# A change to a kernel

A Trainium2 kernel in Tile for eight cores. Each change is traced through the code before it is run; then its result is given, and at the end why.

## The inputs

From the reference program:

~~~python
D_MODEL = 1024
BATCH = 1
SEQ = 1024
DEPTH = 2
ROPE_THETA = 10000.0
NORM_EPS = 1e-6
QBLK = 128
NEG = -1e30
A_HEADS = 6
A_HEAD_DIM = 64
A_CONFIGS = ((128, 1), (512, 4), (2048, 16))
B_HEADS = 6
B_NOPE = 64
B_ROPE = 32
B_V = 64
B_Q_LORA = 384
B_KV_LORA = 128
C_HEADS = 4
C_QK = 32
C_V = 2 * C_QK
C_SUBLN_EPS = 1e-5
A_WIDTH = A_HEADS * A_HEAD_DIM
B_WIDTH = B_HEADS * B_V
C_WIDTH = C_HEADS * C_V
MIX_WIDTH = A_WIDTH + B_WIDTH + C_WIDTH
IN_SPLITS = (A_WIDTH, A_WIDTH, A_WIDTH,
             B_Q_LORA, B_KV_LORA, B_ROPE,
             C_HEADS * 2 * C_QK, C_HEADS * 2 * C_QK, C_WIDTH)
IN_COLS = int(sum(IN_SPLITS))
D_FF = 4 * D_MODEL
kernel_name = "hybrid_dilated_mla_diffattn_block"
_drawn_inputs = setup_float32
def setup_float32(seed: int = 0) -> dict:
    key = jax.random.key(0)
    ks = jax.random.split(key, 16)
    def nrm(k, shape, fan):
        return jax.random.normal(k, shape, jnp.float32) * (fan ** -0.5)
    def gain(k, shape):
        return 1.0 + 0.02 * jax.random.normal(k, shape, jnp.float32)
    return {
        "x": jax.random.normal(ks[0], (BATCH, SEQ, D_MODEL), jnp.float32),
        "ln1_g": gain(ks[1], (DEPTH, D_MODEL)),
        "w_in": nrm(ks[2], (DEPTH, D_MODEL, IN_COLS), D_MODEL),
        "mla_q_norm_g": gain(ks[3], (DEPTH, B_Q_LORA)),
        "mla_w_uq": nrm(ks[4], (DEPTH, B_Q_LORA, B_HEADS * (B_NOPE + B_ROPE)), B_Q_LORA),
        "mla_kv_norm_g": gain(ks[5], (DEPTH, B_KV_LORA)),
        "mla_w_ukv": nrm(ks[6], (DEPTH, B_KV_LORA, B_HEADS * (B_NOPE + B_V)), B_KV_LORA),
        "diff_lambda": 0.1 * jax.random.normal(ks[7], (DEPTH, 4, C_QK), jnp.float32),
        "diff_subln_g": gain(ks[8], (DEPTH, C_V)),
        "w_o": nrm(ks[9], (DEPTH, MIX_WIDTH, D_MODEL), MIX_WIDTH),
        "ln2_g": gain(ks[10], (DEPTH, D_MODEL)),
        "w_up": nrm(ks[11], (DEPTH, D_MODEL, D_FF), D_MODEL),
        "w_down": nrm(ks[12], (DEPTH, D_FF, D_MODEL), D_FF),
        "final_g": gain(ks[13], (D_MODEL,)),
    }
def setup_float32(seed=0):
    import zlib
    import numpy as np
    out = dict(_drawn_inputs(seed))
    spreads = {}
    factors = {'ln1_g': 3.273,
     'mla_q_norm_g': 8.0,
     'mla_kv_norm_g': 8.0,
     'diff_subln_g': 5.413,
     'final_g': 2.725}
    for name, (base, spread) in spreads.items():
        noise = np.random.default_rng([zlib.crc32(name.encode()), seed]).standard_normal(out[name].shape)
        drawn = base * np.exp(spread * noise) if base else spread * noise
        out[name] = jnp.asarray(drawn.astype(out[name].dtype))
    for name, factor in factors.items():
        out[name] = (out[name] * factor).astype(out[name].dtype)
    return out
def setup_inputs():
    return {k: jnp.asarray(v).astype(jnp.bfloat16) for k, v in setup_float32(0).items()}
~~~

## The kernel

This version passes the check below. Parts that the changes do not touch are left out, as marked.

~~~python
import math
from contextlib import ExitStack
import ml_dtypes
import numpy as np
import concourse.bass as bass
from concourse import mybir
BF = mybir.dt.bfloat16
F32 = mybir.dt.float32
F16 = mybir.dt.float16
ACT = mybir.ActivationFunctionType
ALU = mybir.AluOpType
AX = mybir.AxisListType
ENG = mybir.EngineType
# ... lines 14 to 25 left out
def rope_table():
    def tab(dim):
# ... lines 28 to 31 left out
        return np.concatenate([c, c, -s, s], axis=1)
    t = np.concatenate([tab(64), tab(32)], axis=1).astype(np.float32)
# ... lines 34 to 53 left out
def kernel(tc, ins, outs):
    nc = tc.nc
    out = outs[0]
    V, S, G, T = nc.vector, nc.scalar, nc.gpsimd, nc.tensor
    rope_d = nc.inline_tensor(rope_table(), name="rope_tab")
    mask_d = nc.inline_tensor(mask_table(), name="mask_tab")
    eye = np.eye(128, dtype=np.float32)
    cst = np.concatenate([eye, -eye, np.ones((128, 128), np.float32)], axis=1)
    cst_d = nc.inline_tensor(cst.astype(ml_dtypes.bfloat16), name="const_bf")
# ... lines 63 to 69 stand in the diff
        pp = es.enter_context(tc.sbuf_pool(name="pp", bufs=4))
        psum = es.enter_context(tc.psum_pool(name="psum", bufs=1))
        PS = psum.tile([128, 8, 512], F32, name="PS")
        nbank = [0]
        def bank_at(b):
            return PS[:, b, :]
        def bank():
# ... lines 77 to 83 stand in the diff
        xb = work.tile([128, 1024], BF, name="xb", tag="xb")
        nc.sync.dma_start(
            out=xb[:],
            in_=ins["x"].rearrange("b (i r) d -> (b r) i d", r=8)[bass.ds(pid, 1), :, :].rearrange("a i d -> (a i) d"),
        )
        def load_row(ap, n, name, eng=None, tag=None):
# ... lines 90 to 99 stand in the diff
        cc_ = const.tile([128, 4], F32, name="cc_")
        for i, v in enumerate((EPS, EPS_C, math.log(1.0 - (0.8 - 0.6 * math.exp(-0.0))), math.log(1.0 - (0.8 - 0.6 * math.exp(-0.3))))):
            G.memset(cc_[:, i : i + 1], v)
        qTA = const.tile([128, 6, 128], F16, name="qTA")
        qTC = const.tile([128, 8, 128], F16, name="qTC")
        qTR = const.tile([128, 6, 128], F16, name="qTR")
        ptb = [const.tile([128, 8, 128], BF, name=f"pt{i}") for i in range(4)]
        G.memset(qTA[:], 0.0)
        G.memset(qTC[:], 0.0)
# ... lines 109 to 114 stand in the diff
            S.activation(a[:], ms, ACT.Ln, bias=bias)
            r = work.tile([128, n], F32, name=name)
            if post is None:
                S.activation(r[:], a[:], ACT.Exp, scale=-0.5)
            else:
                S.activation(r[:], a[:], ACT.Exp, scale=-0.5, bias=post)
            return r
        def split(src, hi, lo):
            S.copy(hi, src)
            if lo is not None:
                V.tensor_tensor(out=lo, in0=src, in1=hi, op=ALU.subtract)
        PIECES = ((0, 512), (512, 256), (768, 256))
        class Norm:
            def __init__(self, g):
                self.g = g
                self.ss = work.tile([128, 3], F32, name="ss")
                self.xg = work.tile([128, 1024], F32, name="xg")
            def sq(self, i, src):
                c0, n = PIECES[i]
                junk = work.tile([128, 512], BF, name="junk")
                S.activation(junk[:, 0:n], src[:, c0 : c0 + n], ACT.Square, scale=1024 ** -0.5, accum_out=self.ss[:, i : i + 1])
# ... lines 136 to 141 stand in the diff
                self.r = rstd_from(self.ss[:, 2:3], b[:], "rx")
            def out(self, dst, c0, n, on_act):
                s_ = slice(c0, c0 + n)
                if on_act:
                    S.activation(dst, self.xg[:, s_], ACT.Copy, scale=self.r[:])
                else:
                    V.tensor_scalar(out=dst, in0=self.xg[:, s_], scalar1=self.r[:], scalar2=None, op0=ALU.mult)
        def add_norm(g, accs):
            nm = Norm(g)
            for i, (c0, n) in enumerate(PIECES):
                a = accs[c0 // 512][:, c0 % 512 : c0 % 512 + n]
                V.tensor_tensor(out=x[:, c0 : c0 + n], in0=a, in1=x[:, c0 : c0 + n], op=ALU.add)
                nm.sq(i, x)
                if i == 0:
                    nm.gain(0, x)
            nm.stats()
            nm.gain(1, x)
            nm.gain(2, x)
            return nm
        def norm_transpose(nm, h_, hT_, act_only=False):
            for q in range(4):
                nm.out(h_[:, 256 * q : 256 * q + 256], 256 * q, 256, on_act=(act_only or q % 2 == 0))
            for q in range(4):
                ps = transpose_ps(h_, 2 * q, 2)
                evac(hT_[:, 2 * q : 2 * q + 2, :], ps[:, 0:256].rearrange("p (a b) -> p a b", b=128))
        alt = [0]
        def evac(o, i):
            alt[0] += 1
            if alt[0] % 2:
# ... lines 171 to 178 stand in the diff
        def transpose_to(dst, src, n, g=4):
            for t in range(0, n, g):
# ... lines 181 to 189 stand in the diff
                r = slice(rows * a, rows * a + rows)
                evac(dst[r, a :: per, :], v[r, 0:cnt, :])
        def do_rope(dst, src, H, half, cos, sin):
            n = 2 * half
            t1 = work.tile([128, H, n], F32, name="rt1", tag="rt1", bufs=2)
            t2 = work.tile([128, H, n], F32, name="rt2", tag="rt2", bufs=2)
            V.tensor_tensor(out=t1[:], in0=src, in1=cos.unsqueeze(1).to_broadcast([128, H, n]), op=ALU.mult)
            for a in range(2):
                sb_ = sin[:, a * half : (a + 1) * half].unsqueeze(1).to_broadcast([128, H, half])
                V.tensor_tensor(out=t2[:, :, a * half : (a + 1) * half], in0=src[:, :, (1 - a) * half : (2 - a) * half], in1=sb_, op=ALU.mult)
            V.tensor_tensor(out=dst, in0=t1[:], in1=t2[:], op=ALU.add)
        cos64, sin64 = rope[:, 0:64], rope[:, 64:128]
        cos32, sin32 = rope[:, 128:160], rope[:, 160:192]
        def wload(src, n, k=8):
            t = ring.tile([128, 4352], BF, name="wt", tag="wt")
# ... lines 205 to 216 stand in the diff
            copy(out=k2[:, t].rearrange("p j (R c) -> p j R c", c=16), in_=src[:, t])
        def act_copy(out, in_):
            S.copy(out, in_)
        class Map:
            def __init__(self, score, mask_full, scale, vrhs, vn, fin, before=None):
                self.score, self.mask_full, self.scale = score, mask_full, scale
                self.vrhs, self.vn, self.fin, self.before = vrhs, vn, fin, before
            def pair(self, p):
                return self.ps[:, PAIR_OFF[p] : PAIR_OFF[p] + 2 * PAIR_W[p]].rearrange("p (b w) -> p b w", b=2)
            def place(self, n):
                s = n % 4
                self.pt = ptb[s]
                self.ps = PS[:, 2 * s : 2 * s + 2, :].rearrange("p a b -> p (a b)")
            def scores(self, js, prs, m0, m1):
# ... lines 231 to 233 left out
                if self.mask_full:
                    T.matmul(ps[:, m0:m1], lhsT=e16[:], rhs=msk[:, m0:m1], start=False, stop=True, skip_group_check=True)
                else:
                    for p in prs:
                        T.matmul(self.pair(p)[:, :, 0:32], lhsT=e16[:], rhs=msk[:, SW : SW + 64].rearrange("p (b w) -> p b w", b=2), start=False, stop=True, skip_group_check=True)
# ... lines 239 to 242 left out
            def copy0(self):
                self.t2 = pp.tile([128, 2, 128], BF, name="t2")
                S.copy(self.t2[:], self.pair(0))
            def mx_op(self, p):
                V.tensor_tensor(out=self.t2[:, :, 32 * p :], in0=self.pair(p), in1=self.t2[:, :, 32 * p :], op=ALU.max)
            def mx_last(self):
                self.tm = pp.tile([128, 128], BF, name="tm")
                V.tensor_tensor(out=self.tm[:], in0=self.t2[:, 0, :], in1=self.t2[:, 1, :], op=ALU.max)
            def flip(self):
                T.matmul(self.ps[:, 640:768], lhsT=self.tm[:], rhs=ident, start=False, stop=True, skip_group_check=True)
# ... lines 253 to 255 left out
            def diag(self):
                self.dg = pp.tile([128, 128], BF, name="dg")
                V.tensor_scalar(out=self.dg[:], in0=nident, scalar1=self.mx[:], scalar2=None, op0=ALU.mult)
            def bias(self):
                for p in (0, 1, 3, 2):
                    r = self.dg[:, 32 * p :].unsqueeze(1).to_broadcast([128, 2, PAIR_W[p]])
                    T.matmul(self.pair(p), lhsT=ones, rhs=r, start=False, stop=True, skip_group_check=True)
            def exp(self):
                for p in (0, 1, 3, 2):
                    S.activation(self.pt[:, 2 * p : 2 * p + 2, 32 * p :], self.pair(p), ACT.Exp, scale=self.scale)
            def recip(self):
                self.rs = pp.tile([128, 1], F32, name="rs")
                V.reciprocal(out=self.rs[:], in_=self.o[:, self.vn - 1 : self.vn])
            def pv(self):
                self.o = self.ps[:, 768 : 768 + self.vn]
                for i, j in enumerate(BLK_ORDER):
                    T.matmul(self.o, lhsT=self.pt[:, j, :], rhs=self.vrhs(j), start=False, stop=(i == 7), skip_group_check=True)
        def run_maps(maps, hooks):
            n = len(maps)
            def at(k):
                return maps[k] if 0 <= k < n else None
            for k in range(n + 4):
                m0, m1, m2, m3, m4 = (at(k - d) for d in range(5))
                if m1:
                    m1.mx_op(1)
                if m0:
                    m0.place(k)
                    m0.s0()
                if m2:
                    m2.reduce()
                if m1:
                    m1.mx_op(3)
                if m2:
                    m2.diag()
                if m4:
# ... lines 291 to 303 stand in the diff
                    m1.flip()
                if m0:
                    m0.s1()
                if m3:
                    m3.pv()
                for f in hooks.get(k, []):
# ... lines 310 to 356 stand in the diff
            def proj_low(ps, w, c0, n):
                for k in range(8):
                    T.matmul(ps, lhsT=hTl[:, k, :], rhs=w[:, k, c0 : c0 + n], start=False, stop=(k == 7), skip_group_check=True)
            def heads(ap, d):
                return ap.rearrange("p (h d) -> p h d", d=d)
            nk = 3 if fine else 2
# ... lines 363 to 365 left out
            kC = work.tile([128, 256], F16, name="kC")
            qC = work.tile([128, 256], F16, name="qC")
            mkA = work.tile([128, 3, 128], F16, name="mkA")
            mvA = work.tile([128, 6, 65], F16, name="mvA")
            mkB = work.tile([128, 3, 128], F16, name="mkB")
            mvB = work.tile([128, 130], F16, name="mvB")
            mkC = work.tile([128, 2, 128], F16, name="mkC")
            mvC = work.tile([128, 4, 65], F16, name="mvC")
            akA = act.tile([128, 8, 384], F16, name="akA", tag="akA")
            avA = act.tile([128, 8, 390], F16, name="avA", tag="avA")
            akB = act.tile([128, 8, 128 * nk], F16, name="akB", tag="akB")
            avB = act.tile([128, 8, 130], F16, name="avB", tag="avB")
            akC = act.tile([128, 8, 256], F16, name="akC")
            avC = act.tile([128, 8, 260], F16, name="avC")
            G.memset(mvA[:, :, 64:65], 1.0)
            G.memset(mvB[:, 128:130], 1.0)
            G.memset(mvC[:, :, 64:65], 1.0)
            G.memset(kB[:, 160:256], 0.0)
            qR = work.tile([128, 256], F16, name="qR")
            G.memset(qR[:, 192:256], 0.0)
            do_rope(heads(kA[:], 64), heads(proj(wka, 0, 384), 64), 6, 32, cos64, sin64)
            psk = proj(wb, 384, 160)
            psq = proj(wb, 0, 384)
            if fine:
                V.scalar_tensor_tensor(out=hl[:], in0=nm.xg[:], scalar=nm.r[:], in1=h[:], op0=ALU.mult, op1=ALU.subtract)
# ... lines 391 to 397 stand in the diff
                proj_low(psq, wb, 0, 384)
            junk2 = work.tile([128, 384], BF, name="junk2")
            ssb = work.tile([128, 2], F32, name="ssb")
            S.activation(junk2[:, 0:128], psk[:, 0:128], ACT.Square, scale=128 ** -0.5, accum_out=ssb[:, 0:1])
            S.activation(junk2[:], psq, ACT.Square, scale=384 ** -0.5, accum_out=ssb[:, 1:2])
            rr = rstd_from(ssb[:], cc_[:, 0:1], "rkv")
            rkv, rq = rr[:, 0:1], rr[:, 1:2]
            psqa = proj(wqa, 0, 384)
            do_rope(kB[:, 128:160].unsqueeze(1), psk[:, 128:160].unsqueeze(1), 1, 16, cos32, sin32)
            cqn = work.tile([128, 384], F16, name="cqn")
            cqT = [work.tile([128, 3, 128], F16, name="cqT")]
            if fine:
                ckf = work.tile([128, 128], F32, name="ckf")
                V.scalar_tensor_tensor(out=ckf[:], in0=psk[:, 0:128], scalar=rkv, in1=gkv[:], op0=ALU.mult, op1=ALU.mult)
                split(ckf[:], kB[:, 0:128], kB[:, 256:384])
                cqf = work.tile([128, 384], F32, name="cqf", tag="rt1", bufs=2)
                V.scalar_tensor_tensor(out=cqf[:], in0=psq, scalar=rq, in1=gq[:], op0=ALU.mult, op1=ALU.mult)
                cql = work.tile([128, 384], F16, name="cql")
                split(cqf[:], cqn[:], cql[:])
                cqT.append(work.tile([128, 3, 128], F16, name="cqTl"))
            else:
# ... lines 419 to 432 stand in the diff
            S.copy(wqn[:].rearrange("p k (h d) -> p k h d", d=64), wuqh[:, :, :, 0:64])
            wkn = work.tile([128, 3, 128], BF, name="wkn")
            S.copy(wkn[:].rearrange("p t (a d) -> p (t a) d", d=64), wukv[:].rearrange("p (h d) -> p h d", d=128)[:, :, 0:64])
            psR = bank()
# ... lines 437 to 447 stand in the diff
                    for k in range(3):
                        T.matmul(ps[:, 128 * t : 128 * t + 128], lhsT=wqn[:, k, 128 * t : 128 * t + 128], rhs=cqT[a][:, k, :], start=(k + a == 0), stop=(k == 2 and a == lows[-1]))
            qnT = [work.tile([128, 3, 128], F16, name=f"qnT{a}") for a in lows]
# ... lines 451 to 457 stand in the diff
                    T.matmul(ps[0:32, 128 * (hh - t0) : 128 * (hh - t0) + 128], lhsT=qR[:, 32 * hh : 32 * hh + 32], rhs=ident, start=True, stop=True)
                S.copy(qTR[0:32, t0:t1, :], heads(ps[0:32, 0 : 128 * (t1 - t0)], 128))
            qaT = [act.tile([128, 2, 3, 128], F16, name=f"qaT{a}") for a in lows]
            for par in range(2):
                ps = bank()
                b = 64 * par
                for t in range(3):
                    for a in lows:
# ... lines 466 to 481 stand in the diff
                def score(ps, j, c0, w, off):
                    T.matmul(ps[:, off : off + w], lhsT=k2A[:, hh // 2, j, :], rhs=qTA[:, hh, c0:], start=(j in (0, 4)), stop=False, skip_group_check=True)
                def fin(pv, rs):
                    S.activation(mixed[:, 64 * hh : 64 * hh + 64], pv[:, 0:64], ACT.Copy, scale=rs[:])
                return Map(score, True, 0.125, lambda j: avA[:, j, 65 * hh : 65 * hh + 65], 65, fin)
            def map_C(m):
                hh = m // 2
                def score(ps, j, c0, w, off):
                    T.matmul(ps[:, off : off + w], lhsT=k2C[:, m // 4, j, :], rhs=qTC[:, m, c0:], start=(j in (0, 4)), stop=False, skip_group_check=True)
                def fin(pv, rs):
                    S.activation(oC[:, m % 2, hh, :], pv[:, 0:64], ACT.Copy, scale=rs[:])
                return Map(score, False, 32 ** -0.5, lambda j: avC[:, j, 65 * hh : 65 * hh + 65], 65, fin)
            def map_B(hh):
                def score(ps, j, c0, w, off):
                    o = ps[:, off : off + w]
                    q = [qaT[a][:, hh % 2, hh // 2, c0:] for a in lows]
                    T.matmul(o, lhsT=k2B[:, 0, j, :], rhs=q[0], start=(j in (0, 4)), stop=False, skip_group_check=True)
                    T.matmul(o, lhsT=k2B[:, 1, j, :], rhs=qTR[:, hh, c0:], start=False, stop=False, skip_group_check=True)
                    if fine:
                        T.matmul(o, lhsT=k2B[:, 0, j, :], rhs=q[1], start=False, stop=False, skip_group_check=True)
                        T.matmul(o, lhsT=k2B[:, 2, j, :], rhs=q[0], start=False, stop=False, skip_group_check=True)
                def fin(pv, rs):
                    S.activation(olat[:, 128 * hh : 128 * hh + 128], pv[:, 0:128], ACT.Copy, scale=rs[:])
# ... lines 505 to 538 stand in the diff
            def tr(dst, src, tiles, b):
                ps = bank_at(b)
                for u, t in enumerate(tiles):
                    T.matmul(ps[:, 128 * u : 128 * u + 128], lhsT=src[:, 128 * t : 128 * t + 128], rhs=ident, start=True, stop=True)
                u = 0
                while u < len(tiles):
                    v = u
                    while v + 1 < len(tiles) and tiles[v + 1] == tiles[v] + 1:
                        v += 1
                    evac(dst[:, tiles[u] : tiles[v] + 1, :], ps[:, 128 * u : 128 * v + 128].rearrange("p (a b) -> p a b", b=128))
# ... lines 549 to 555 stand in the diff
            def d_21():
                tr(olT, olat, (4, 5), 2)
                ps = bank_at(3)
                for hh in range(6):
                    T.matmul(ps[:, 64 * hh : 64 * hh + 64], lhsT=olT[:, hh, :], rhs=wukv[:, 128 * hh + 64 : 128 * hh + 128], start=True, stop=True)
                S.copy(mixed[:, 384:768], ps[:, 0:384])
            def d_22():
# ... lines 563 to 583 stand in the diff
                for f in range(4):
                    for k in range(8):
                        T.matmul(ps[:, 128 * f : 128 * f + 128], lhsT=wu[c][:, k, 128 * f : 128 * f + 128], rhs=h2T[:, k, :], start=(k == 0), stop=(k == 7))
                ru = work.tile([128, 512], F16, name="ru", bufs=2)
                S.activation(ru[:], ps, ACT.Relu)
                V.tensor_tensor(out=uT[:, 4 * c : 4 * c + 4, :].rearrange("p a b -> p (a b)"), in0=ru[:], in1=ru[:], op=ALU.mult)
# ... lines 590 to 606 stand in the diff
            for c in range(4):
                inc = cc.remote_dma_broadcast_einops(evs[c][:], ys[c], remote_sem=cc.sems[c], repeat="R p f -> S p R f")
            for c in range(4):
                cc.wait_inc(cc.sems[c], inc, acquire=[evs[c][:]])
        ov = out.rearrange("b (i r) d -> (b i) r d", r=8)
        for c in range(4):
            nc.sync.dma_start(out=ov[:, :, 256 * c : 256 * c + 256], in_=evs[c][:])
~~~

## The check

Each version is built for the chip and then run in the instruction-level simulator with its race detector on. The run must end, and the outputs must be finite and agree with the reference within bounds. A version can fail by a data race, a semaphore race, a deadlock, NaN or inf, wrong values, a read of memory that it has not written, or a refusal by the build. The simulator fills memory that was never written with NaN and refuses most reads of bytes that still belong to an earlier tile. Tile gives a tile its slot at its first write; tiles of one tag take their slots in the order in which the code first writes them, while other ready work may be reordered; a deadlock over slots is found when the kernel is built.

## Change 1, to the kernel above

~~~diff
--- before.py
+++ after.py
@@ -63,7 +63,7 @@
     eye16_d = nc.inline_tensor(eye.astype(np.float16), name="eye_f16")
     with ExitStack() as es:
         const = es.enter_context(tc.sbuf_pool(name="const", bufs=1))
-        ring = es.enter_context(tc.sbuf_pool(name="ring", bufs=8))
+        ring = es.enter_context(tc.sbuf_pool(name="ring", bufs=9))
         lw = es.enter_context(tc.sbuf_pool(name="lw", bufs=1))
         act = es.enter_context(tc.sbuf_pool(name="act", bufs=1))
         work = es.enter_context(tc.sbuf_pool(name="work", bufs=1))
@@ -77,7 +77,7 @@
             b = nbank[0] % 8
             nbank[0] += 1
             return bank_at(b)
-        es.enter_context(tc.manual_schedule(engines={ENG.PE, ENG.Activation, ENG.DVE, ENG.SP}))
+        es.enter_context(tc.manual_schedule(engines={ENG.PE, ENG.Activation, ENG.DVE, ENG.SP, ENG.Pool}))
         S.preload_act_table_set("natural_log_exp_and_others")
         pid = nc.sync.partition_id()
         x = act.tile([128, 1024], F32, name="x")
@@ -90,10 +90,18 @@
             t = work.tile([128, n], BF, name=name, tag=tag or name)
             (eng or nc.sync).dma_start(out=t[:], in_=ap.partition_broadcast(128))
             return t
-        g1 = load_row(ins["ln1_g"][0], 1024, "g1", S)
+        def load_g(ap):
+            t = work.tile([1, 1024], BF, name="g", tag="g")
+            nc.sync.dma_start(out=t[:], in_=ap.unsqueeze(0))
+            return t
+        def spread_g(g, b):
+            for c in range(2):
+                T.matmul(bank_at(b + c), lhsT=ones[0:1, :], rhs=g[:, 512 * c : 512 * c + 512], start=True, stop=True)
+            return PS[:, b : b + 2, :].rearrange("p a b -> p (a b)")
         cb = const.tile([128, 384], BF, name="cb")
         S.dma_start(out=cb[:], in_=cst_d[:, :])
         ident, nident, ones = cb[:, 0:128], cb[:, 128:256], cb[:, 256:384]
+        g1 = load_g(ins["ln1_g"][0])
         rope = const.tile([128, 192], F32, name="rope")
         e16 = const.tile([128, 128], F16, name="e16")
         msk = const.tile([128, SW + 64], F16, name="msk")
@@ -109,6 +117,7 @@
         G.memset(qTR[:], 0.0)
         for t in ptb:
             G.memset(t[:], 0.0)
+        G.tensor_copy(out=x[:], in_=xb[:])
         def rstd_from(ms, bias, name, post=None):
             n = ms.shape[1]
             a = work.tile([128, n], F32, name=name + "l")
@@ -136,6 +145,10 @@
             def gain(self, i, src):
                 c0, n = PIECES[i]
                 V.tensor_tensor(out=self.xg[:, c0 : c0 + n], in0=src[:, c0 : c0 + n], in1=self.g[:, c0 : c0 + n], op=ALU.mult)
+            def whole(self, src):
+                junk = work.tile([128, 1024], BF, name="junk0", tag="h", bufs=2)
+                S.activation(junk[:], src, ACT.Square, scale=1024 ** -0.5, accum_out=self.ss[:, 2:3])
+                self.r = rstd_from(self.ss[:, 2:3], cc_[:, 0:1], "rx")
             def stats(self):
                 b = work.tile([128, 1], F32, name="ssb0")
                 V.tensor_scalar(out=b[:], in0=self.ss[:, 0:1], scalar1=self.ss[:, 1:2], scalar2=EPS, op0=ALU.add, op1=ALU.add)
@@ -171,8 +184,8 @@
                 S.copy(o, i)
             else:
                 V.tensor_copy(out=o, in_=i)
-        def transpose_ps(src, t0, m):
-            ps = bank()
+        def transpose_ps(src, t0, m, b=None):
+            ps = bank() if b is None else bank_at(b)
             for u in range(m):
                 T.matmul(ps[:, 128 * u : 128 * u + 128], lhsT=src[:, 128 * (t0 + u) : 128 * (t0 + u) + 128], rhs=ident, start=True, stop=True)
             return ps
@@ -181,9 +194,9 @@
                 m = min(g, n - t)
                 ps = transpose_ps(src, t, m)
                 evac(dst[:, t : t + m, :], ps[:, 0 : 128 * m].rearrange("p (a b) -> p a b", b=128))
-        def transpose_scatter(dst, src, n, rows, heads):
+        def transpose_scatter(dst, src, n, rows, heads, b=None):
             per = 128 // rows
-            ps = transpose_ps(src, 0, n)
+            ps = transpose_ps(src, 0, n, b)
             v = ps[:, 0 : 128 * n].rearrange("p (a b) -> p a b", b=128)
             for a in range(per):
                 cnt = (heads - a + per - 1) // per
@@ -205,12 +218,14 @@
             v = t[:, 0 : k * n].rearrange("p (k n) -> p k n", k=k)
             nc.sync.dma_start(out=v, in_=src.rearrange("(k p) n -> p k n", p=128))
             return v
-        def gather(mine_k, mine_v, all_k, all_v):
+        def gather(mine_k, mine_v, all_k, all_v, after=None):
             with tc.collective(replica_groups=GROUPS, shared_outs=[all_k[:], all_v[:]], sems=1) as cc:
                 inc = cc.remote_dma_broadcast_einops(all_k[:], mine_k[:], remote_sem=cc.sems[0], repeat="R p f -> S p R f")
                 inc += cc.remote_dma_broadcast_einops(
                     all_v[:], mine_v[:], remote_sem=cc.sems[0], repeat="R (j c) f -> S (R c) j f", sizes={"c": 16}
                 )
+                if after:
+                    after()
                 cc.wait_inc(cc.sems[0], inc, acquire=[all_k[:], all_v[:]])
         def permute_k(k2, all_k, n, t, copy):
             src = all_k[:].rearrange("p R (t j c) -> p t j R c", t=n, c=16)
@@ -291,13 +306,13 @@
                     m4.recip()
                 if m2:
                     m2.bias()
-                if m0:
-                    m0.copy0()
                 if m1:
                     m1.mx_op(2)
                     m1.mx_last()
                 if m4:
                     m4.fin(m4.o, m4.rs)
+                if m0:
+                    m0.copy0()
                 if m2:
                     m2.exp()
                 if m1:
@@ -310,47 +325,42 @@
                     f()
         for l in range(2):
             fine = l == 0
+            st = {} if l == 0 else {"g1": gp}
             lam_init = 0.8 - 0.6 * math.exp(-0.3 * l)
             w_in = ins["w_in"][l]
-            small = S if l == 0 else nc.sync
-            if l == 1:
-                g1 = load_row(ins["ln1_g"][1], 1024, "g1")
             wka = wload(w_in[:, 384:768], 384)
             if l == 0:
                 nc.sync.dma_start(out=rope[:], in_=rope_d[bass.ds(pid, 1), :, :].rearrange("a i d -> (a i) d"))
+            wva = wload(w_in[:, 768:1152], 384)
             wb = wload(w_in[:, 1152:1696], 544)
-            wva = wload(w_in[:, 768:1152], 384)
-            gq = load_row(ins["mla_q_norm_g"][l], 384, "gq", small)
-            gkv = load_row(ins["mla_kv_norm_g"][l], 128, "gkv", small)
-            gsub = load_row(ins["diff_subln_g"][l], 64, "gsub", small)
-            lp = load_row(ins["diff_lambda"][l].rearrange("a b -> (a b)"), 128, "lp", small)
             wqa = wload(w_in[:, 0:384], 384)
+            gq = load_row(ins["mla_q_norm_g"][l], 384, "gq")
+            gkv = load_row(ins["mla_kv_norm_g"][l], 128, "gkv")
             wuq = lw.tile([128, 3, 576], BF, name="wuq")
             nc.sync.dma_start(out=wuq[:], in_=ins["mla_w_uq"][l].rearrange("(k p) n -> p k n", p=128))
-            wc = wload(w_in[:, 1952:2464], 512)
             wukv = lw.tile([128, 768], BF, name="wukv")
             nc.sync.dma_start(out=wukv[:], in_=ins["mla_w_ukv"][l])
-            wqc = wload(w_in[:, 1696:1952], 256)
-            if l == 0:
-                nc.sync.dma_start(out=msk[:], in_=mask_d[bass.ds(pid, 1), :, :].rearrange("a i d -> (a i) d"))
-                S.dma_start(out=e16[:], in_=eye16_d[:, :])
-            g2 = load_row(ins["ln2_g"][l], 1024, "g2", tag="g2")
+            gate = work.tile([128, 2, 16], F16, name="gate")
+            gated = work.tile([1, 2, 16], F16, name="gated")
+            def hold(i):
+                G.memset(gate[:, i], 0.0)
+                nc.sync.dma_start(out=gated[:, i], in_=gate[0:1, i])
             h = work.tile([128, 1024], F16, name="h", tag="h", bufs=2)
             hT = act.tile([128, 8, 128], F16, name="hT", tag="hT")
             if l == 0:
-                nm = Norm(g1)
+                gp = spread_g(g1, 6)
+                nm = Norm(gp)
+                nm.whole(xb[:])
                 for i in range(3):
-                    nm.sq(i, xb)
                     nm.gain(i, xb)
-                nm.stats()
             else:
-                nm = add_norm(g1, acc)
-            norm_transpose(nm, h, hT, fine)
+                nm = add_norm(st["g1"], acc)
+            norm_transpose(nm, h, hT)
             if fine:
-                hl = work.tile([128, 1024], F16, name="hl", tag="h", bufs=2)
-                hTl = act.tile([128, 8, 128], F16, name="hTl", tag="uT")
-            def proj(w, c0, n):
-                ps = bank()[:, 0:n]
+                hl = work.tile([128, 1024], F16, name="hl", tag="xb")
+                hTl = act.tile([128, 8, 128], F16, name="hTl", tag="hT2")
+            def proj(w, c0, n, b=None):
+                ps = (bank() if b is None else bank_at(b))[:, 0:n]
                 for k in range(8):
                     T.matmul(ps, lhsT=hT[:, k, :], rhs=w[:, k, c0 : c0 + n], start=(k == 0), stop=(k == 7))
                 return ps
@@ -391,7 +401,15 @@
             ps = proj(wva, 0, 384)
             transpose_to(mkA, kA, 3)
             S.copy(mvA[:, :, 0:64], heads(ps, 64))
-            gather(mkA[:].rearrange("p t f -> p (t f)"), mvA[:].rearrange("p h d -> p (h d)"), akA, avA)
+            gather(mkA[:].rearrange("p t f -> p (t f)"), mvA[:].rearrange("p h d -> p (h d)"), akA, avA, lambda: hold(0))
+            wc = wload(w_in[:, 1952:2464], 512)
+            if l == 0:
+                nc.sync.dma_start(out=e16[:], in_=eye16_d[:, :])
+                nc.sync.dma_start(out=msk[:], in_=mask_d[bass.ds(pid, 1), :, :].rearrange("a i d -> (a i) d"))
+            wqc = wload(w_in[:, 1696:1952], 256)
+            gsub = load_row(ins["diff_subln_g"][l], 64, "gsub")
+            lp = load_row(ins["diff_lambda"][l].rearrange("a b -> (a b)"), 128, "lp")
+            g2 = load_g(ins["ln2_g"][l])
             if fine:
                 transpose_to(hTl, hl, 8)
                 proj_low(psk, wb, 384, 160)
@@ -419,14 +437,11 @@
                 V.scalar_tensor_tensor(out=kB[:, 0:128], in0=psk[:, 0:128], scalar=rkv, in1=gkv[:], op0=ALU.mult, op1=ALU.mult)
                 V.scalar_tensor_tensor(out=cqn[:], in0=psq, scalar=rq, in1=gq[:], op0=ALU.mult, op1=ALU.mult)
             S.copy(mvB[:, 0:128], kB[:, 0:128])
-            psc = proj(wc, 0, 512)
             transpose_to(mkB, kB, nk)
             gather(mkB[:, 0:nk, :].rearrange("p t f -> p (t f)"), mvB, akB, avB)
             transpose_to(cqT[0], cqn, 3)
             if fine:
                 transpose_to(cqT[1], cql, 3)
-            do_rope(heads(kC[:], 32), heads(psc[:, 0:256], 32), 8, 16, cos32, sin32)
-            S.copy(mvC[:, :, 0:64], heads(psc[:, 256:512], 64))
             lows = range(len(cqT))
             wuqh = wuq[:].rearrange("p k (h d) -> p k h d", d=96)
             wqn = work.tile([128, 3, 384], BF, name="wqn")
@@ -437,11 +452,8 @@
             for a in lows:
                 for k in range(3):
                     T.matmul(heads(psR[:, 0:192], 32), lhsT=cqT[a][:, k, :], rhs=wuqh[:, k, :, 64:96], start=(k + a == 0), stop=(k == 2 and a == lows[-1]))
-            psqc = proj(wqc, 0, 256)
             do_rope(heads(qA[:], 64), heads(psqa, 64), 6, 32, cos64, sin64)
             do_rope(heads(qR[:, 0:192], 32), heads(psR[:, 0:192], 32), 6, 16, cos32, sin32)
-            transpose_to(mkC, kC, 2)
-            gather(mkC[:].rearrange("p t f -> p (t f)"), mvC[:].rearrange("p h d -> p (h d)"), akC, avC)
             ps = bank()
             for t in range(3):
                 for a in lows:
@@ -451,7 +463,6 @@
             split(heads(ps[:, 0:384], 128), qnT[0][:], qnT[1][:] if fine else None)
             wkT = work.tile([128, 3, 128], BF, name="wkT")
             transpose_to(wkT, wkn[:].rearrange("p a b -> p (a b)"), 3)
-            do_rope(heads(qC[:], 32), heads(psqc, 32), 8, 16, cos32, sin32)
             for t0, t1 in ((0, 4), (4, 6)):
                 ps = bank()
                 for hh in range(t0, t1):
@@ -466,16 +477,10 @@
                         T.matmul(ps[:, 128 * t : 128 * t + 128], lhsT=wkT[b : b + 64, t, :], rhs=qnT[a][b : b + 64, t, :], start=(a == 0), stop=(a == lows[-1]))
                 split(heads(ps[:, 0:384], 128), qaT[0][:, par], qaT[1][:, par] if fine else None)
             transpose_scatter(qTA, qA, 3, 64, 6)
-            transpose_scatter(qTC, qC, 2, 32, 8)
-            gate = work.tile([1, 16], F16, name="gate")
-            nc.sync.dma_start(out=gate[:], in_=avC[0:1, 0, 0:16])
-            wo = [wload(ins["w_o"][l][:, 512 * c : 512 * c + 512], 512) for c in range(2)]
-            wu = [wload(ins["w_up"][l][:, 512 * c : 512 * c + 512], 512) for c in range(8)]
-            wd = [wload(ins["w_down"][l][512 * c : 512 * c + 512, :], 1024, k=4) for c in range(8)]
             mixed = act.tile([128, 1024], F16, name="mixed")
             oC = work.tile([128, 2, 4, 64], F32, name="oC")
             olat = work.tile([128, 768], F16, name="olat")
-            k2A = act.tile([128, 3, 8, 128], F16, name="k2A")
+            k2A = act.tile([128, 3, 8, 128], F16, name="k2A", tag="k2A")
             k2C = act.tile([128, 2, 8, 128], F16, name="k2C")
             k2B = act.tile([128, nk, 8, 128], F16, name="k2B", tag="k2B")
             def map_A(hh):
@@ -505,34 +510,53 @@
                 return Map(score, False, 96 ** -0.5, lambda j: avB[:, j, 0:129], 129, fin)
             permute_k(k2A, akA, 3, 0, V.tensor_copy)
             permute_k(k2A, akA, 3, 1, act_copy)
-            for t in range(2):
-                permute_k(k2C, akC, 2, t, G.tensor_copy)
-            for t in range(nk):
-                permute_k(k2B, akB, nk, t, G.tensor_copy)
-            permute_k(k2A, akA, 3, 2, G.tensor_copy)
+            def c_proj():
+                st["psc"] = proj(wc, 0, 512, 6)
+                st["psqc"] = proj(wqc, 0, 256, 7)
+                do_rope(heads(kC[:], 32), heads(st["psc"][:, 0:256], 32), 8, 16, cos32, sin32)
+                S.copy(mvC[:, :, 0:64], heads(st["psc"][:, 256:512], 64))
+            def c_keys():
+                tr(mkC, kC, (0, 1), 5)
+                gather(mkC[:].rearrange("p t f -> p (t f)"), mvC[:].rearrange("p h d -> p (h d)"), akC, avC, lambda: hold(1))
+                st["wo"] = [wload(ins["w_o"][l][:, 512 * c : 512 * c + 512], 512) for c in range(2)]
+                st["wu"] = [wload(ins["w_up"][l][:, 512 * c : 512 * c + 512], 512) for c in range(8)]
+                st["wd"] = [wload(ins["w_down"][l][512 * c : 512 * c + 512, :], 1024, k=4) for c in range(8)]
+                do_rope(heads(qC[:], 32), heads(st["psqc"], 32), 8, 16, cos32, sin32)
+                permute_k(k2B, akB, nk, 0, G.tensor_copy)
+                permute_k(k2B, akB, nk, 1, G.tensor_copy)
+                if fine:
+                    permute_k(k2B, akB, nk, 2, V.tensor_copy)
+                for t in range(2):
+                    permute_k(k2C, akC, 2, t, G.tensor_copy)
+                permute_k(k2A, akA, 3, 2, G.tensor_copy)
+            def c_queries():
+                transpose_scatter(qTC, qC, 2, 32, 8, 6)
             def lam_1():
                 lpv = lp[:].rearrange("p (a b d) -> p a b d", a=2, b=2)
                 lpr = work.tile([128, 2, 32], F32, name="lpr")
                 V.tensor_tensor(out=lpr[:], in0=lpv[:, :, 0, :], in1=lpv[:, :, 1, :], op=ALU.mult)
-                lsum = work.tile([128, 2], F32, name="lsum")
-                V.tensor_reduce(out=lsum[:], in_=lpr[:], axis=AX.X, op=ALU.add)
-                lex = work.tile([128, 2], F32, name="lex")
-                S.activation(lex[:], lsum[:], ACT.Exp)
-                nlam = work.tile([128, 1], F32, name="nlam")
-                V.tensor_scalar(out=nlam[:], in0=lex[:, 1:2], scalar1=lex[:, 0:1], scalar2=-lam_init, op0=ALU.subtract, op1=ALU.add)
-                return nlam
-            st = {}
+                st["lpr"] = lpr
+            def lam_2():
+                st["lsum"] = work.tile([128, 2], F32, name="lsum")
+                V.tensor_reduce(out=st["lsum"][:], in_=st["lpr"][:], axis=AX.X, op=ALU.add)
+            def lam_3():
+                st["lex"] = work.tile([128, 2], F32, name="lex")
+                S.activation(st["lex"][:], st["lsum"][:], ACT.Exp)
+            def lam_4():
+                st["nlam"] = work.tile([128, 1], F32, name="nlam")
+                V.tensor_scalar(out=st["nlam"][:], in0=st["lex"][:, 1:2], scalar1=st["lex"][:, 0:1], scalar2=-lam_init, op0=ALU.subtract, op1=ALU.add)
             def c_1():
-                nlam = lam_1()
-                V.scalar_tensor_tensor(out=oC[:, 0], in0=oC[:, 1], scalar=nlam[:], in1=oC[:, 0], op0=ALU.mult, op1=ALU.add)
+                V.scalar_tensor_tensor(out=oC[:, 0], in0=oC[:, 1], scalar=st["nlam"][:], in1=oC[:, 0], op0=ALU.mult, op1=ALU.add)
             def c_2():
                 sqC = work.tile([128, 4, 64], F32, name="sqC")
                 V.scalar_tensor_tensor(out=sqC[:], in0=oC[:, 0], scalar=1.0 / 64, in1=oC[:, 0], op0=ALU.mult, op1=ALU.mult)
-                ssC = work.tile([128, 4], F32, name="ssC")
-                V.tensor_reduce(out=ssC[:], in_=sqC[:], axis=AX.X, op=ALU.add)
-                st["rC"] = rstd_from(ssC[:], cc_[:, 1:2], "rC", post=cc_[:, 2 + l : 3 + l])
+                st["ssC"] = work.tile([128, 4], F32, name="ssC")
+                V.tensor_reduce(out=st["ssC"][:], in_=sqC[:], axis=AX.X, op=ALU.add)
             def c_3():
+                st["rC"] = rstd_from(st["ssC"][:], cc_[:, 1:2], "rC", post=cc_[:, 2 + l : 3 + l])
+            def c_4():
                 V.tensor_tensor(out=oC[:, 1], in0=oC[:, 0], in1=st["rC"][:].unsqueeze(2).to_broadcast([128, 4, 64]), op=ALU.mult)
+            def c_5():
                 V.tensor_tensor(out=heads(mixed[:, 768:1024], 64), in0=oC[:, 1], in1=gsub[:].unsqueeze(1).to_broadcast([128, 4, 64]), op=ALU.mult)
             mT = act.tile([128, 8, 128], F16, name="mT", tag="hT2")
             olT = work.tile([128, 6, 128], F16, name="olT")
@@ -549,7 +573,7 @@
                     u = v + 1
             def w_o(ks, c):
                 for k in ks:
-                    T.matmul(bank_at(4 + c), lhsT=mT[:, k, :], rhs=wo[c][:, k, :], start=(k == 0), stop=(k == 2))
+                    T.matmul(bank_at(4 + c), lhsT=mT[:, k, :], rhs=st["wo"][c][:, k, :], start=(k == 0), stop=(k == 2 + c))
             def d_20():
                 tr(mT, mixed, (0, 1, 6, 7), 0)
                 tr(olT, olat, (0, 1, 2, 3), 1)
@@ -563,21 +587,24 @@
                 w_o((0, 1, 6, 7), 0)
                 tr(mT, mixed, (3, 4, 5), 0)
                 w_o((0, 1, 6, 7), 1)
+                st["g2"] = spread_g(g2, 6)
                 tr(mT, mixed, (2,), 1)
                 w_o((3, 4, 5), 0)
-                w_o((3, 4, 5), 1)
                 w_o((2,), 0)
-                w_o((2,), 1)
-            maps = [map_A(hh) for hh in range(4)] + [map_C(m) for m in range(8)] + [map_B(hh) for hh in range(6)] + [map_A(hh) for hh in (4, 5)]
-            run_maps(maps, {16: [c_1], 17: [c_2], 18: [c_3], 21: [d_20], 22: [d_21], 23: [d_22]})
-            if l == 0:
-                V.tensor_copy(out=x[:], in_=xb[:])
-            nm = add_norm(g2, [bank_at(4), bank_at(5)])
+                w_o((2, 4, 5, 3), 1)
+                st["g1"] = load_g(ins["ln1_g"][1] if l == 0 else ins["final_g"][:])
+            maps = [map_A(hh) for hh in range(4)] + [map_B(hh) for hh in range(2)] + [map_C(m) for m in range(8)] + [map_B(hh) for hh in range(2, 6)] + [map_A(hh) for hh in (4, 5)]
+            run_maps(
+                maps,
+                {0: [c_proj], 1: [c_keys], 2: [c_queries], 6: [lam_1], 7: [lam_2], 8: [lam_3], 9: [lam_4], 17: [c_1], 18: [c_2], 19: [c_3], 20: [c_4], 21: [c_5, d_20], 22: [d_21], 23: [d_22]},
+            )
+            wu, wd = st["wu"], st["wd"]
+            nm = add_norm(st["g2"], [bank_at(4), bank_at(5)])
             h2 = work.tile([128, 1024], F16, name="h2", tag="h", bufs=2)
             h2T = act.tile([128, 8, 128], F16, name="h2T", tag="hT")
-            nbank[0] = 6
+            nbank[0] = 0
             norm_transpose(nm, h2, h2T)
-            uT = act.tile([128, 32, 128], BF, name="uT", tag="uT")
+            uT = act.tile([128, 32, 128], BF, name="uT", tag="akA")
             acc = [bank_at(6), bank_at(7)]
             for c in range(8):
                 ps = bank_at(c % 6)
@@ -590,17 +617,18 @@
             def down(f, c):
                 T.matmul(acc[c], lhsT=uT[:, f, :], rhs=wd[f // 4][:, f % 4, 512 * c : 512 * c + 512], start=(f == 0), stop=(f == 31))
             for f in range(24):
+                if f == 12:
+                    gp = spread_g(st["g1"], 0)
                 for c in range(2):
                     down(f, c)
             for c in range(2):
                 for f in range(24, 32):
                     down(f, c)
-            nbank[0] = 0
-        gf = load_row(ins["final_g"][:], 1024, "gf", tag="g2")
-        nm = add_norm(gf, acc)
+            nbank[0] = 2
+        nm = add_norm(gp, acc)
         yt = work.tile([128, 4, 256], BF, name="y", tag="h", bufs=2)
         ys = [yt[:, c, :] for c in range(4)]
-        evs = [act.tile([128, 8, 256], BF, name=f"ev{c}", tag=t) for c, t in enumerate(("akA", "avA", "uT", "akB"))]
+        evs = [act.tile([128, 8, 256], BF, name=f"ev{c}", tag=t) for c, t in enumerate(("akA", "avA", "k2A", "akB"))]
         for c in range(4):
             nm.out(ys[c], 256 * c, 256, on_act=(c % 2 == 0))
         with tc.collective(replica_groups=GROUPS, shared_outs=[e[:] for e in evs], sems=4) as cc:
~~~

### Trace

1. The diff, hunk by hunk:
- Ring 8 to 9 slots; Pool joins the manually ordered engines.
- `load_g`/`spread_g`: gains become a [1,1024] row (tag `g`) spread by K=1 matmuls into two PSUM banks.
- `G.tensor_copy(x, xb)` moves early onto Pool.
- `whole`: one Square with junk on tag `h`, `ss[:, 2:3]`, EPS from `cc_`.
- `transpose_ps`, `transpose_scatter`, `proj` take a bank; `gather` takes `after`.
- `copy0` moves below `fin`.
- Load order changes; `gate`/`gated`/`hold` added; `hl` goes to tag `xb`, `hTl` to `hT2`.
- Family C work moves to hooks 0 to 2; k2B/k2C/k2A copies to hook 1; lambda and subln are split.
- `w_o` stop flags, map order, `uT` on tag `akA`, ev2 on tag `k2A`, `gp`, `nbank` resets.

2. Gains. `lhsT=ones[0:1, :]` is [1,128], `rhs` is [1,512], both bf16 on partition 0, and each output is one full bank. `cb` is loaded before use. `gain` has `in0` in SBUF and `in1` in PSUM; the Trainium skill's PSUM page allows VectorE only one PSUM tensor input, and this is one. In `add_norm`, the add reads acc from PSUM and x from SBUF: also one.

3. `whole`: scale 1024^-0.5 makes the accumulated sum the mean, and `cc_[:, 0:1]` holds EPS by an earlier `G.memset`. Only column 2 of `ss` is written and only column 2 is read. Junk takes slot 0 of tag `h`, `h` slot 1, `h2` slot 0 again once junk is released. No unwritten byte is read.

4. `x`: is it written under that name before its first read? The Pool copy comes after the xb load in code; the first reader is the mid-layer `add_norm`. `hl` takes the xb slot only after the Pool copy, the Square and the gains, none of which depends on `hl`. bf16 to fp32 between SBUF tiles is legal on Pool.

5. Rotating banks, layer 0 from 0: gp sits in 6, 7. Transposes 0-3, wka 4, psk 5, psq 6 (gains are already read in code order), wva 7, mkA 0, hTl 1-2, psqa 3, mkB 4, cqT 5 and 6 (psk, psq consumed), psR 7, qn 0, wkT 1, qTR 2-3 (psqa roped before), par 4-5, qTA 6. Layer 1 from 2: transposes 2-5, wka 6, psk 7, psq 0, wva 1, mkA 2, psqa 3, mkB 4, cqT 5, psR 6, qn 7, wkT 0, qTR 1-2, par 3-4, qTA 5. Every reuse follows the last read, and Tile orders the same-bank pairs.

6. Hooks against map slots. At k=0, `c_proj` writes banks 6, 7 while map 0 holds 0, 1. At k=1, `tr(..., 5)` uses bank 5 while maps 0, 1 hold 0-3; the qC rope reads bank 7. At k=2, the scatter uses bank 6 while map 2 holds 4, 5. Map 3 takes 6, 7 at k=3. `tr` is defined before `run_maps` calls the hooks. No bank is taken from live data.

7. Are keys ready? Maps 4, 5 are B and start at k=4, after the k2B copies of hook 1. C maps are 6 to 13; k2C comes at hook 1, qTC at hook 2. A maps 0-3 use `hh // 2` of 0 and 1, filled before; A4, A5 are maps 18, 19 and use index 2, filled at hook 1.

8. End of the maps. C's last map 13 finishes at k=17, above hook `c_1`. `c_5` precedes `d_20` at 21. B heads 4, 5 (maps 16, 17) finish at 20 and 21, before `d_21` at 22. Map 19 finishes at 23, before `d_22`. Banks 0, 1 (map 16, done at 20), 2, 3 (map 17, done at 21), 4, 5 (map 18, done at 22) and 6, 7 (map 19, done at 23) are free when reused. `w_o` for c=0 ends with k=2, for c=1 with 3, matching `stop=(k == 2 + c)`; both start with 0.

9. `copy0` later: does `fin` or `s1` disturb pair 0? `copy0` reads columns from `PAIR_OFF[0]`, `fin` only reads columns from 768, and `s1` is still later. `mx_op(1)` runs at the next k. The body of `s0` is left out, but its place relative to `recip` and `fin` is unchanged.

10. Can the SP queue lock on ring slots? Indices per layer: wka 0, wva 1, wb 2, wqa 3, wc 4, wqc 5, wo 6-7, wu 8-15, wd 16-23. With nine slots wu7 (15) waits for wo0 and wd0 for wo1, both released at k=23; wd1 to wd7 wait for wu0 to wu6. Nothing needed before k=23 is queued behind them: msk, e16, gsub, lp, g2 are issued earlier. The next g1 row is behind wd7, and its reader on PE is at f=12, after all of the up matmuls. Layer 1's wka waits for wu7, wva for wd0, and so on: all earlier PE work. No cycle.

11. `hold`: the SP copy waits for a Pool memset issued after the broadcasts are coded. Gather A needs wka, wva, loaded before; gather C needs wc, loaded before hold(1). `gate[0:1, i]` is written by the memset it waits for. Tag `g`, one slot: g1 is spread, then g2 loads, is spread at k=23, then the next g1 loads. No cycle here either. How `tc.collective` treats foreign instructions inside its block is not printed.

12. Tag `akA`: could a peer write layer 1's akA over a live `uT`? akA is in `shared_outs`, and the collective has ready signals that peers wait for; they depend on the slot's release, as for any reused gather buffer. k2A, with ev2 on its tag, is last read by map 19.

13. gp at f=12 uses banks 0, 1, whose up results were read; acc stays in 6, 7. `nbank[0] = 2` keeps the layer 1 transposes off 0, 1.

14. Space, bytes per partition: ring 9 x 8704 = 78336; lw 4992; act 60608 (akA now 8192, `uT` tag gone); pp 4128; const about 16528 taking SW as 640; work about 46732 taking kA, kB, qA as 768 each. Sum 211324, with rounding to 32 near 211940, against about 208 KiB. Left-out lines make this an estimate. Net growth is about +8704 - 6144 - 2048 + 96, or 608. It fits narrowly.

15. No fault found. The riskiest new access is `uT` sharing the remotely written akA slot, closed by `shared_outs=[all_k[:], all_v[:]]`; the narrow space sum is the remaining doubt. The forecast is a pass.

Verdict before the run: it passes the check (chance of passing: 78 in 100).

### Result

The version passed the check.

## Why change 1 passed

A near version was refused by the build:

~~~text
ValueError: Not enough space for pool "pp" with 4.25 kb per partition, max_allocated=0 in MemoryType.SB. There was 1.125 kb per partition left
Pool allocated at kernel.py:88
~~~

From that version to this one:

~~~diff
--- before.py
+++ after.py
@@ -92,5 +92,5 @@
             return t
         def load_g(ap):
-            t = work.tile([1, 1024], BF, name="g", tag="g", bufs=2)
+            t = work.tile([1, 1024], BF, name="g", tag="g")
             nc.sync.dma_start(out=t[:], in_=ap.unsqueeze(0))
             return t
@@ -147,5 +147,5 @@
                 V.tensor_tensor(out=self.xg[:, c0 : c0 + n], in0=src[:, c0 : c0 + n], in1=self.g[:, c0 : c0 + n], op=ALU.mult)
             def whole(self, src):
-                junk = work.tile([128, 1024], BF, name="junk0", tag="hl")
+                junk = work.tile([128, 1024], BF, name="junk0", tag="h", bufs=2)
                 S.activation(junk[:], src, ACT.Square, scale=1024 ** -0.5, accum_out=self.ss[:, 2:3])
                 self.r = rstd_from(self.ss[:, 2:3], cc_[:, 0:1], "rx")
@@ -358,5 +358,5 @@
             norm_transpose(nm, h, hT)
             if fine:
-                hl = work.tile([128, 1024], F16, name="hl", tag="hl")
+                hl = work.tile([128, 1024], F16, name="hl", tag="xb")
                 hTl = act.tile([128, 8, 128], F16, name="hTl", tag="hT2")
             def proj(w, c0, n, b=None):
~~~

The tightest place is SBUF space. `ring` grew to `bufs=9`, one more slot of 4352 bf16 elements, or 8704 bytes per partition. Giving `uT` the tag `akA`, and both 1024-wide gains the single tag `g`, pays most of that back, so the kernel ends with little to spare.

The near version shows how little. Its message says that `pp` needs 4.25 kb per partition and that 1.125 kb was left, a shortfall of 3.125 kb. Two choices separate it from this version. `load_g` used `bufs=2`; a [1, 1024] bf16 tile still reserves 2048 bytes on every partition, so the second slot cost 2 kb. `junk0` and `hl` shared a tag of their own, `hl`, another 2 kb. Here `g` has one slot, `junk0` sits in `h` and `hl` in `xb`. That frees 4 kb, making 5.125 kb before `pp` and 0.875 kb after it. The deciding rule, that every pool must fit in what is left per partition, comes from the message.

The sharing is sound because the lifetimes do not overlap. `G.tensor_copy(out=x[:], in_=xb[:])`, the Square and the gains read `xb` without needing `hl`. Each `g` row is spread by matmuls before the next load needs its slot.

On a chip. No chip run of this version is shown, and a pass in the simulator leaves that open.

The trace in hindsight. The forecast was right. Step 14 decided it: the net growth recounts to 8704 - 6144 - 2048 + 96 = 608 bytes, and the verdict "fits narrowly" agrees with the 0.875 kb that the near message implies. Steps 3, 4, 10 and 11 cover the shared tags `h`, `xb` and `g`. 

The space total rested on left-out lines, among them the shapes of `kA`, `kB` and `qA`, and `SW`. The pass settles that doubt, and also step 11's doubt about instructions inside the `tc.collective` block, as far as the build and the simulator go. Step 9 rested on the unprinted body of `s0`.

To carry over. When a change adds a slot to a large ring, add up every pool per partition, counting a one-partition tile at its full row bytes. Where tags are merged to pay for the slot, check that each old tile's last reader does not depend on the new one.
